# A change to a kernel

A Trainium2 kernel in Tile. Each change is traced through the code before it is run; then its result is given, and at the end why.

## The inputs

From the reference program:

~~~python
D_MODEL = 1024
BATCH = 1
SEQ = 1024
DEPTH = 1
GRID_W = 64
CTX_LEN = 256
D_MIX = D_MODEL
N_GROUPS = 4
D_GROUP = D_MIX // N_GROUPS
CONV_WIDTH = 31
FNET_HEADS = 4
FNET_HEAD_DIM = D_GROUP // FNET_HEADS
NA_HEADS = 4
NA_HEAD_DIM = D_GROUP // NA_HEADS
NA_WIN_ROWS = 8
NA_WIN_COLS = 16
NA_QBLOCK_COLS = 16
NA_KBLOCK_COLS = NA_QBLOCK_COLS + NA_WIN_COLS
SSM_GROUP_CH = 16
SSM_GROUPS = D_GROUP // SSM_GROUP_CH
SSM_STATE = 64
D_FF = 4 * D_MODEL
EPS = 1e-6
COLS_CONV = 2 * D_GROUP
COLS_FNET = D_GROUP
COLS_NA = 3 * D_GROUP
COLS_SSM = D_GROUP
IN_COLS = COLS_CONV + COLS_FNET + COLS_NA + COLS_SSM
kernel_name = "hybrid_parallel_group_dit_block"
_first_inputs = setup_inputs
_narrow_inputs = setup_inputs
~~~

The reference program's inputs, by name, type and shape:

~~~text
x: float32 [1, 1024, 1024]
c: float32 [1, 1024]
ctx: float32 [1, 256, 1024]
c_ctx: float32 [1024]
w_mod: float32 [1, 1024, 6144]
b_mod: float32 [1, 6144]
g_norm_mix: float32 [1, 1024]
w_in: float32 [1, 1024, 1792]
conv_w_dw: float32 [1, 31, 256]
conv_b_dw: float32 [1, 256]
conv_ln_g: float32 [1, 256]
conv_ln_b: float32 [1, 256]
conv_w_pw: float32 [1, 256, 256]
conv_b_pw: float32 [1, 256]
fnet_w: float32 [1, 256, 256]
fnet_b: float32 [1, 256]
na_rpb: float32 [1, 4, 15, 31]
ssm_a_re: float32 [1, 2, 16, 64]
ssm_a_im: float32 [1, 2, 16, 64]
ssm_log_dt: float32 [1, 2, 16]
ssm_b_re: float32 [1, 2, 16, 64, 16]
ssm_b_im: float32 [1, 2, 16, 64, 16]
ssm_c_re: float32 [1, 2, 16, 16, 64]
ssm_c_im: float32 [1, 2, 16, 16, 64]
ssm_d: float32 [1, 256]
ssm_w_glu: float32 [1, 256, 512]
ssm_b_glu: float32 [1, 512]
g_group: float32 [1, 1024]
w_out: float32 [1, 1024, 1024]
b_out: float32 [1, 1024]
g_norm_mlp: float32 [1, 1024]
w_ff1: float32 [1, 1024, 4096]
b_ff1: float32 [1, 4096]
w_ff2: float32 [1, 4096, 1024]
b_ff2: float32 [1, 1024]
g_final: float32 [1024]
~~~

## The kernel

This version passes the check below. Parts that the changes do not touch are left out, as marked.

~~~python
from contextlib import ExitStack
import numpy as np
import concourse.bass as bass
import concourse.tile as tile
from concourse import mybir
F32 = mybir.dt.float32
F32R = mybir.dt.float32r
I32 = mybir.dt.int32
AF = mybir.ActivationFunctionType
ALU = mybir.AluOpType
AX = mybir.AxisListType
PSUM = bass.MemoryType.PSUM
DRAM = bass.MemoryType.DRAM
P = 128
T = 1024
H = 512
TC = 256
EPS = 1e-6
MAGIC = 12582912.0
TWO_PI = 6.2831845
PI_ = 3.14159225
NQ = 190
COLS = {}
# ... lines 24 to 30 left out
NCOLS = _n
CST = {}
# ... lines 33 to 37 left out
NCST = _n
def ap(t, off, pat):
    return bass.AP(tensor=t.tensor, offset=t.offset + off, ap=[list(p) for p in pat])
def body(tc, A, out, dbg=None):
    nc = tc.nc
    V, S, G, PE, SP = nc.vector, nc.scalar, nc.gpsimd, nc.tensor, nc.sync
    dbg = dbg or {}
    es = ExitStack()
    def open_pool(name, side=None, space=None, stack=None):
        kw = dict(name=name, bufs=1)
        if space is not None:
            kw["space"] = space
        if side is not None:
            kw["side"] = side
        if space is not DRAM:
            kw["reuse_waits"] = "tile"
        return (stack or es).enter_context(tc.tile_pool(**kw))
    def tap(name, src):
        if name in dbg:
            SP.dma_start(dbg[name], src)
    const = open_pool("const", "left")
    wts = open_pool("wts", "left")
    gv = open_pool("gv", "left")
# ... lines 61 to 64 left out
    def psum_phase(**tags):
        if cur:
            cur["stack"].close()
        cur["stack"] = ExitStack()
        cur["pool"] = open_pool("psum", space=PSUM, stack=cur["stack"])
        cur["tags"] = tags
    def ps_tile(tag, name, n=512):
        return cur["pool"].tile([P, n], F32, name=name, tag=tag, bufs=cur["tags"][tag])
    def mm_tile(name="mm"):
        return ps_tile("mm", name)
    def at_tile(name="at"):
        return ps_tile("at", name)
    psum_phase(mm=2, at=4, gv=1, gn=1)
    cols = const.tile([P, NCOLS], F32, name="cols")
    SP.dma_start(cols, A["cols"])
    cst = const.tile([P, NCST], F32, name="cst")
    SP.dma_start(cst, A["cst"])
    def C(name, i=0, n=1):
        o, w = COLS[name]
        return cols[:, o + i:o + i + n]
    def K(name):
        o, w = CST[name]
        return cst[:, o:o + w]
    ident = K("ident")
    ones = const.tile([P, P], F32, name="ones")
    V.memset(ones, 1.0)
    inv256 = const.tile([P, P], F32, name="inv256")
    V.memset(inv256, 1.0 / 256)
    invc = const.tile([P, 2], F32, name="invc")
    V.memset(invc[:, 0:1], 1.0 / 1024)
    V.memset(invc[:, 1:2], 1.0 / 256)
    epsc = const.tile([P, 1], F32, name="epsc")
    V.memset(epsc, EPS)
    mod = const.tile([P, 6, 8, 2], F32, name="mod")
    gsc = const.tile([P, 8, 2], F32, name="gsc")
    gsc2 = const.tile([P, 8], F32, name="gsc2")
    gb2 = const.tile([P, 8], F32, name="gb2")
    sT = const.tile([P, 8, 32], F32, name="sT")
    V.memset(sT, 0.0)
    cc = C("cc", 0, 16)
    cth = const.tile([P, 16], F32, name="cth")
    S.activation(cth, cc, AF.Tanh, scale=0.5)
    V.scalar_tensor_tensor(sT[:, :, 0:2], cth.rearrange("p (k v) -> p k v", v=2), 1.0,
                           cc.rearrange("p (k v) -> p k v", v=2), ALU.add, ALU.mult)
    def gemv(pool, wm, n, place, pt=None):
        pg = (pt or at_tile)("pg")
# ... lines 111 to 114 left out
        rows = pool.tile([P, n], F32, name="gv_rows", tag="gv_rows", bufs=2)
        S.copy(rows, pg[:, :n])
        pc = (pt or at_tile)("pc")
# ... lines 118 to 121 left out
    def set_mod(t, k, src):
        V.tensor_scalar(mod[:, t, k, :src.shape[-1]], src, 0.5, C("b_mod", t * 8 + k), ALU.mult, ALU.add)
    def rstd_col(pool, pt, acc, n, wi):
        nb = n // P
        pa = pt("pa")
        for b in range(nb):
            PE.matmul(pa[:, b:b + 1], acc[:, b * P:(b + 1) * P], invc[:, wi:wi + 1], start=True, stop=True)
        sd = pool.tile([P, 4], F32, name="sd", tag="sd", bufs=2)
        S.activation(sd[:, :nb], pa[:, :nb], AF.Sqrt, bias=epsc)
        rc = pool.tile([P, 4], F32, name="rc", tag="rc", bufs=2)
        V.reciprocal(rc[:, :nb], sd[:, :nb])
        return rc
    def rstd_row(pt, rc, n):
        pb = pt("pb")
        for b in range(n // P):
            PE.matmul(pb[:, b * P:(b + 1) * P], rc[:, b:b + 1].to_broadcast([P, P]), ident, start=True, stop=True)
        return pb
    def rstd_bc(pool, acc, n, wi, pt):
        return rstd_row(pt, rstd_col(pool, pt, acc, n, wi), n)
    def sumsq(pool, xs, n, eng=V):
        acc = pool.tile([P, n], F32, name="acc", tag="sqa", bufs=2)
        for k in range(8):
            if k == 0:
                S.activation(acc, xs[k], AF.Square)
            else:
                sq = pool.tile([P, n], F32, name="sq", tag="nt", bufs=3)
                S.activation(sq, xs[k], AF.Square)
                eng.tensor_tensor(acc, acc, sq, ALU.add)
        return acc
    def normchunk(pool, x, n, g, sh, pb, name, tag, hpool):
        t = pool.tile([P, n], F32, name="nt", tag="nt", bufs=3)
        V.scalar_tensor_tensor(t, x, g, pb[:, :n], ALU.mult, ALU.mult)
        nb = 32 if tag == "h" else 16
        hi = hpool.tile([P, n], F32R, name=name + "h", tag=tag, bufs=nb)
        S.activation(hi, t, AF.Identity, bias=sh)
        lo = hpool.tile([P, n], F32R, name=name + "l", tag=tag, bufs=nb)
        V.scalar_tensor_tensor(lo, t, sh, hi.bitcast(F32), ALU.add, ALU.subtract)
        return hi, lo
    def modnorm(pool, acc, xs, n, gcol, scol, name, tag, hpool):
        pb = rstd_bc(pool, acc, n, 0, at_tile)
        hl_ = [normchunk(pool, xs[k], n, gcol(k), scol(k), pb, name, tag, hpool) for k in range(8)]
        return [x[0] for x in hl_], [x[1] for x in hl_]
    def load_w(src, lo_eng=None, name="w"):
        raw = wts.tile([P, 8, P], F32, name="wraw", tag="wraw", bufs=3)
        SP.dma_start(raw, src)
        hi = wts.tile([P, 8, P], F32R, name="whi", tag="whi", bufs=3)
        S.activation(hi, raw, AF.Copy)
        lo = wts.tile([P, 8, P], F32R, name="wlo", tag="wlo", bufs=3)
        (lo_eng or G).tensor_tensor(lo, raw, hi.bitcast(F32), ALU.subtract)
        return hi, lo
    def mm3(o, pairs):
        n = len(pairs)
        for i, (sh, sl, mh, ml) in enumerate(pairs):
            PE.matmul(o, sh, mh, start=i == 0, stop=False)
            PE.matmul(o, sh, ml, start=False, stop=False)
            PE.matmul(o, sl, mh, start=False, stop=i == n - 1)
    def split(dst_hi, dst_lo, src, lo_eng=None):
        S.activation(dst_hi, src, AF.Copy)
        (lo_eng or G).tensor_tensor(dst_lo, src, dst_hi.bitcast(F32), ALU.subtract)
    def group_norm_d(pool, g, src, dst):
        sq = [pool.tile([P, H], F32, name="gsq", tag="gsq", bufs=2) for _ in range(2)]
        for m in range(2):
            S.activation(sq[m], src[m], AF.Square)
        V.tensor_tensor(sq[0], sq[0], sq[1], ALU.add)
        rs = rstd_bc(pool, sq[0], H, 1, lambda name: ps_tile("gn", name))
        for m in range(2):
            V.scalar_tensor_tensor(src[m], src[m], C("g_group", 2 * g + m), rs, ALU.mult, ALU.mult)
            SP.dma_start(dst[m], src[m])
    qk_d = dram.tile([512, T], F32, name="qk_d")
    kc_d = dram.tile([256, TC], F32, name="kc_d")
    v_d = dram.tile([T, 256], F32, name="v_d")
    vc_d = dram.tile([TC, 256], F32, name="vc_d")
    u_d = dram.tile([2, P, T], F32, name="u_d")
    us_d = dram.tile([256, 8, 160], F32, name="us_d")
    kb = dram.tile([16, 16, 15, 16], F32, name="kb")
    ys_d = dram.tile([256, 8, P], F32, name="ys_d")
    yg_d = dram.tile([2, 2, P, T], F32, name="yg_d")
# ... lines 199 to 201 left out
    def load_x(hf):
        x = [p1.tile([P, 2, H], F32, name="x", tag="x", bufs=8) for _ in range(4)]
        for q in range(4):
            SP.dma_start(x[q], A["xT"][:, 2 * q:2 * q + 2, hf * H:(hf + 1) * H])
        xt.append([x[k // 2][:, k % 2, :] for k in range(8)])
    hh, hl = [[], []], [[], []]
    def norm_x(hf, pb, k):
        a_, b_ = normchunk(p1, xt[hf][k], H, gsc[:, k, 0:1], mod[:, 0, k, 0:1], pb, "x", "h", hp)
        hh[hf].append(a_)
        hl[hf].append(b_)
    pbs = []
    for hf in range(2):
        load_x(hf)
        pbs.append(rstd_bc(p1, sumsq(p1, xt[hf], H, (V, G)[hf]), H, 0, at_tile))
    FIRST = (12, 13, 8)
    cw = {}
    def load_wm(k):
        r = [p1.tile([P, 4, 256], F32, name="wm", tag="wm", bufs=3),
             wts.tile([P, 4, 256], F32, name="wm", tag="wraw", bufs=3)]
        for q in range(2):
            SP.dma_start(r[q], A["wmodA"][k][:, 4 * q:4 * q + 4, :])
        return lambda k_: r[k_ // 4][:, k_ % 4, :]
    for k in range(8):
        gemv(p1, load_wm(k), 256, lambda b, src, k=k: set_mod(b, k, src))
        V.tensor_scalar(gsc[:, k, :], mod[:, 1, k, :], 1.0, C("g_mix", k), ALU.add, ALU.mult)
        if k < 3:
            cw[FIRST[k]] = load_w(A["w_in"][FIRST[k]], V)
        for hf in range(2):
            norm_x(hf, pbs[hf], k)
    st.close()
    cts = ExitStack()
    xp = open_pool("ctxp", "left", stack=cts)
    mod_state = [0, None]
    gvp = ps_tile("gv", "gvp")
    def mods(n):
        for _ in range(n):
            i, rows = mod_state
            if i < 32:
                wm = wts.tile([P, 8, P], F32, name="wmB", tag="wraw", bufs=3)
                SP.dma_start(wm, A["wmodB"][i])
                pg = gvp[:, i % 2 * P:i % 2 * P + P]
                for k in range(8):
                    q = k % 4
                    PE.matmul(pg[32 * q:32 * q + 32, :], sT[:, k, :], wm[:, k, :], start=k < 4, stop=k >= 4,
                              skip_group_check=True)
            if rows is not None:
                t, k = divmod(i - 1, 8)
                c0 = 2 * P + 2 * (i - 1)
                PE.matmul(gvp[:, c0:c0 + 2], rows, K("sel"), start=True, stop=True, skip_group_check=True)
                if k == 7:
                    V.scalar_tensor_tensor(mod[:, 2 + t], gvp[:, c0 - 14:c0 + 2].rearrange("p (k v) -> p k v", v=2), 0.5,
                                           C("b_mod", (2 + t) * 8, 8)[:, :, None].to_broadcast([P, 8, 2]),
                                           ALU.mult, ALU.add)
            mod_state[1] = None
            if i < 32:
                mod_state[0], mod_state[1] = i + 1, gv.tile([P, P], F32, name="gv_rows", tag="gv_rows", bufs=2)
                S.copy(mod_state[1], pg)
    def x_steps(w, hf, done, tag="mm"):
        o = ps_tile(tag, "mm")
        for k in range(8):
            for i, (a_, b_) in enumerate(((w[0], hh), (w[0], hl), (w[1], hh))):
                PE.matmul(o, a_[:, k, :], b_[hf][k], start=k == 0 and i == 0, stop=k == 7 and i == 2)
                yield
        done(o)
    def x_tile(w, hf, tag="mm"):
        r = []
        for _ in x_steps(w, hf, r.append, tag):
            pass
        return r[0]
    def e2_tile(name):
        return xp.tile([P, H], F32, name=name, tag="e2", bufs=4)
    def ev_ssm(m, hf, o):
        t = e2_tile("pS").rearrange("p (j c) -> p j c", j=8)
        S.copy(t[:, ::-1, :], o.rearrange("p (c j) -> p j c", j=8))
        S.dma_start(us_d[m * P:(m + 1) * P, :, 32 + hf * 64:96 + hf * 64], t)
    def ev_k(ti, hf, o):
        t = e2_tile("kt")
        S.copy(t, o)
        S.dma_start(qk_d[(ti - 6) * P:(ti - 5) * P, hf * H:(hf + 1) * H], t)
    def ev_q(ti, hf, o):
        t = e2_tile("qt")
        S.copy(t.rearrange("p (j r c) -> p j r c", j=4, c=16), o.rearrange("p (r j c) -> p j r c", j=4, c=16))
        S.dma_start(qk_d[(ti - 6) * P:(ti - 5) * P, hf * H:(hf + 1) * H], t)
    def ev_u(ti, hf, o):
        t = e2_tile("ut")
        S.copy(t, o)
        S.dma_start(u_d[ti - 4, :, hf * H:(hf + 1) * H], t)
    ctt = []
    for k in range(8):
        ctt.append(xp.tile([P, TC], F32, name="ctt", tag="hc", bufs=16))
        SP.dma_start(ctt[k], A["ctxT"][:, k, :])
    for hf in range(2):
        for ti in FIRST:
            o = x_tile(cw[ti], hf, "gn" if ti == 8 else "mm")
            if ti >= 12:
                ev_ssm(ti - 12, hf, o)
            else:
                ev_k(ti, hf, o)
            if hf == 1:
                mods(2)
    ch, cl = modnorm(xp, sumsq(xp, ctt, TC), ctt, TC,
                     lambda k: gsc[:, k, 1:2], lambda k: mod[:, 0, k, 1:2], "c", "hc", xp)
    def c_tile(w):
        o = mm_tile()
        mm3(o[:, :TC], [(w[0][:, k, :], w[1][:, k, :], ch[k], cl[k]) for k in range(8)])
        return o
    for m in range(2):
        o = c_tile(cw[12 + m])
        pC = xp.tile([P, 8, 32], F32, name="pC", tag="pC", bufs=1)
        S.copy(pC[:, ::-1, :], o[:, :TC].rearrange("p (c j) -> p j c", j=8))
        S.dma_start(us_d[m * P:(m + 1) * P, :, 0:32], pC)
    def k_ctx(ti):
        o = c_tile(cw[ti])
        kc = xp.tile([P, TC], F32, name="kc", tag="pC", bufs=1)
        S.copy(kc, o[:, :TC])
        S.dma_start(kc_d[(ti - 8) * P:(ti - 7) * P, :], kc)
# ... lines 318 to 322 left out
    def tn(name, pool=None):
        return (pool or tp).tile([P, 16], F32, name="t_" + name)
    E_ = G
# ... lines 326 to 328 left out
    def expparts(x, pre):
# ... lines 330 to 339 left out
        ni = tp.tile([P, 16], I32, name="t_" + pre + "i")
# ... lines 341 to 343 left out
    def tt(o, a, b, op, eng=None):
        (eng or E_).tensor_tensor(o, a, b, op)
        return o
    are, aim = C("are", 0, 16), C("aim", 0, 16)
# ... lines 348 to 356 left out
    def frac(x):
        E_.tensor_scalar(kk, x, MAGIC, MAGIC, ALU.add, ALU.subtract)
        tt(x, x, kk, ALU.subtract)
# ... lines 360 to 366 left out
    S.activation(sn, tau, AF.Sin, scale=TWO_PI)
    S.activation(s2, tau, AF.Sin, scale=PI_)
    tt(cm, s2, s2, ALU.mult)
    E_.tensor_scalar(cm, cm, -2.0, 1.0, ALU.mult, ALU.mult)
    pw_r = tp.tile([P, 10, 16], F32, name="pw_r")
    pw_i = tp.tile([P, 10, 16], F32, name="pw_i")
# ... lines 373 to 393 left out
    def cmul(orr, oi, ar_, ai_, br_, bi_, shape, tg, eng, neg_i=False):
        def tmp_():
            if shape is None:
                return sp.tile([P, 2, 160], F32, name="cm", tag="ss", bufs=4).rearrange(
                    "p a b -> p (a b)")[:, :256].rearrange("p (a b) -> p a b", a=16)
            return tp.tile(shape, F32, name="cm", tag=tg, bufs=2)
# ... lines 400 to 409 left out
    def powstep(lo, n, base):
        bc = lambda t: t[:, base, None, :].to_broadcast([P, n, 16])
        cmul(pw_r[:, lo:lo + n, :], pw_i[:, lo:lo + n, :], bc(pw_r), bc(pw_i),
             pw_r[:, lo - base:lo - base + n, :], pw_i[:, lo - base:lo - base + n, :], [P, n, 16], f"pt{n}", E_)
# ... lines 414 to 417 left out
    pa_r = sp.tile([P, 10, 16], F32, name="pa_r")
    pa_i = sp.tile([P, 10, 16], F32, name="pa_i")
    pb_r = sp.tile([P, 8, 16], F32, name="pb_r")
    pb_i = sp.tile([P, 8, 16], F32, name="pb_i")
# ... lines 422 to 436 left out
    bn = [sp.tile([P, 2, 160], F32, name="bn", tag="ss", bufs=4).rearrange("p a b -> p (a b)")[:, :256]
          for _ in range(2)]
    cn = sp.tile([P, 2, 256], F32, name="cn")
# ... lines 440 to 444 left out
    bb_r = sp.tile([P, 16, 16], F32, name="bb_r")
    bb_i = sp.tile([P, 16, 16], F32, name="bb_i")
    cmul(bb_r, bb_i, bc16(zr), bc16(zi), b3(bn[0]), b3(bn[1]), None, "ss", G)
    tst.close()
    bm = sp.tile([P, 2, 16, 32], F32, name="bm")
# ... lines 450 to 452 left out
    GB = 2
    NB_ = 16 // GB
# ... lines 455 to 457 left out
    def tmp(name, w, tag):
        return sp2.tile([P, GB, w], F32, name=name, tag=tag, bufs=2)
    def tms(name, w):
        return sp.tile([P, GB, w], F32, name=name, tag="ss", bufs=4)
    cx_ = sp.tile([P, 2, GB, 240], F32, name="cx_")
    G.memset(cx_, 0.0)
    def ssm_setup(b):
# ... lines 465 to 476 left out
        ca = sp.tile([P, 2, GB, 160], F32, name="ca", tag="ca", bufs=3)
# ... lines 478 to 494 left out
        kt_ = sp.tile([32 * GB, 240], F32, name="kt_", tag="kt_", bufs=2)
# ... lines 496 to 498 left out
        tz = sp.tile([P, GB, P], F32, name="tz", tag="tz", bufs=3)
# ... lines 500 to 503 left out
        wt = sp.tile([P, GB, 2, P], F32, name="wt", tag="wt", bufs=3)
# ... lines 505 to 510 left out
    def ssm_tables(b):
        g0 = GB * b
        ph, p2 = [sp2.tile([P, GB, NQ], F32, name=n, tag=n, bufs=1) for n in ("ph", "p2")]
# ... lines 514 to 522 left out
        snt = sp2.tile([P, GB, NQ], F32, name="snt", tag="sn", bufs=2)
        cst_ = sp2.tile([P, GB, NQ], F32, name="cst_", tag="cs_", bufs=2)
        S.activation(fl(snt), fl(ph), AF.Sin, scale=-TWO_PI)
        S.activation(fl(p2), fl(ph), AF.Sin, scale=PI_)
# ... lines 527 to 529 left out
    def ssm_main(b, ca, tz, wt, snt, cst_):
        g0 = GB * b
        U = sp2.tile([P, GB, 192], F32, name="U", tag="U", bufs=2)
# ... lines 533 to 535 left out
        Ss = sp2.tile([P, 2, GB, NQ], F32, name="Ss", tag="Ss", bufs=2)
# ... lines 537 to 565 left out
        py = at_tile("py")
# ... lines 567 to 584 left out
    for hf in range(2):
# ... lines 586 to 588 left out
    for ti in (4, 5):
        w = load_w(A["w_in"][ti])
        for hf in range(2):
            ev_u(ti, hf, x_tile(w, hf))
            mods(1)
    wv = []
    for q in range(2):
        wv.append(load_w(A["w_v"][q]))
    wv = [[t.rearrange("p a b -> p (a b)").rearrange("p (k c) -> p k c", c=256) for t in w] for w in wv]
    for tb in range(10):
        o = mm_tile()
        pairs = []
        for k in range(8):
            if tb < 8:
                hf, b = divmod(tb, 4)
                a_, b_ = hh[hf][k][:, b * P:(b + 1) * P], hl[hf][k][:, b * P:(b + 1) * P]
            else:
                b = tb - 8
                a_, b_ = ch[k][:, b * P:(b + 1) * P], cl[k][:, b * P:(b + 1) * P]
            pairs.append((a_, b_, wv[k // 4][0][:, k % 4, :], wv[k // 4][1][:, k % 4, :]))
        mm3(o[:, :256], pairs)
        vt = xp.tile([P, 256], F32, name="vt", tag="vt", bufs=1)
        S.copy(vt, o[:, :256])
        if tb < 8:
            S.dma_start(v_d[tb * P:(tb + 1) * P, :], vt)
        else:
            S.dma_start(vc_d[(tb - 8) * P:(tb - 7) * P, :], vt)
    for ti in (6, 7):
        w = load_w(A["w_in"][ti])
        for hf in range(2):
            ev_q(ti, hf, x_tile(w, hf))
            mods(1)
    tap("qk", qk_d)
    tap("v", v_d)
    cts.close()
    cs = ExitStack()
    cp = open_pool("conv", "left", stack=cs)
    vs = []
    for m in range(2):
        v = cp.tile([P, T + 30], F32, name=f"cv{m}")
        V.memset(v[:, 0:15], 0.0)
        V.memset(v[:, T + 15:T + 30], 0.0)
        vs.append(v)
    wdw = cp.tile([P, 62], F32, name="wdw")
    V.tensor_scalar(wdw, C("w_dw", 0, 62), 0.5, None, ALU.mult)
    def conv_in(m):
        w = load_w(A["w_in"][2 + m])
        gth = [cp.tile([P, H], F32, name="cth", tag="csq", bufs=2) for _ in range(2)]
        for hf in range(2):
            S.activation(gth[hf], x_tile(w, hf), AF.Tanh, scale=0.5)
        w = load_w(A["w_in"][m])
        for hf in range(2):
            V.scalar_tensor_tensor(vs[m][:, 15 + hf * H:15 + (hf + 1) * H], gth[hf], 1.0, x_tile(w, hf),
                                   ALU.add, ALU.mult)
    sh = open_pool("shared", "left", stack=cs)
    ka = open_pool("keys", "left", stack=cs)
    gl = ExitStack()
    gp = open_pool("glu", "left", stack=gl)
    q4 = lambda name, dt=F32: sh.tile([P, T], dt, name=name, tag="q4", bufs=9)
    fwr = gp.tile([P, 2, 256], F32, name="fwr", tag="gsq", bufs=2)
    SP.dma_start(fwr, A["w_fnet"])
    fwh = gp.tile([P, 2, 256], F32R, name="fwh")
    fwl = gp.tile([P, 2, 256], F32R, name="fwl")
    split(fwh, fwl, fwr)
    zz = q4("zz")
    altr, z5 = zz[0:1, 0:257], zz[0:1, 512:768]
    SP.dma_start(altr, A["alt"])
    ut = [q4("fu") for _ in range(2)]
    for m in range(2):
        SP.dma_start(ut[m], u_d[m])
    dft = []
    for i in range(2):
        dft.append(q4("dft").rearrange("p (a b) -> p a b", a=4))
        SP.dma_start(dft[i], A["dft"][:, 4 * i:4 * i + 4, :])
    ue, uo = [], []
    for m in range(2):
        t = q4("eo")
        ue.append(t[:, 0:H])
        uo.append(t[:, H:T])
        V.tensor_copy(ue[m][:, 0:1], ut[m][:, 0:1])
        V.memset(uo[m][:, 0:1], 0.0)
# ... lines 670 to 675 left out
    Z = []
# ... lines 677 to 707 left out
    for m in range(2):
        pp, pq = ws[m]
        ws[m] = w = q4("ab")
        S.copy(w[:, 0:H], pp)
        S.copy(w[:, H:T], pq)
    for m in range(2):
        w = ws[m]
        a_, b_ = gp.tile([P, H], F32, name="fa", tag="gsq", bufs=2), gp.tile([P, H], F32, name="fb", tag="gsq", bufs=2)
        V.tensor_tensor(a_[:, 0:256], w[:, 0:256], w[:, 256:512], ALU.add)
        V.tensor_tensor(a_[:, 256:512], w[:, 0:256], w[:, 256:512], ALU.subtract)
        G.tensor_tensor(b_[:, 0:256], w[:, 512:768], w[:, 768:1024], ALU.add)
        V.tensor_tensor(b_[:, 256:512], w[:, 512:768], w[:, 768:1024], ALU.subtract)
        f = q4("ff")
        V.tensor_copy(f[:, 0:1], a_[:, 0:1])
        V.tensor_tensor(f[:, 1:256], a_[:, 1:256], b_[:, 0:255], ALU.subtract)
        V.tensor_copy(f[:, 256:257], b_[:, 511:512])
        V.tensor_tensor(f[:, 511:256:-1], a_[:, 257:512], b_[:, 256:511], ALU.add)
        V.tensor_copy(f[:, 512:513], a_[:, 256:257])
        G.tensor_tensor(f[:, 513:768], a_[:, 257:512], b_[:, 256:511], ALU.subtract)
        V.tensor_copy(f[:, 768:769], b_[:, 255:256])
        V.tensor_tensor(f[:, T - 1:768:-1], a_[:, 1:256], b_[:, 0:255], ALU.add)
        if m == 0:
            tap("f0", f)
        fh.append(q4("fh", F32R))
        fl_.append(q4("fl_", F32R))
        split(fh[m], fl_[m], f)
    norms = []
    for hf in range(2):
        sl = slice(hf * H, (hf + 1) * H)
        yf = q4("yf").rearrange("p (m c) -> p m c", m=2)
        for m in range(2):
            ms = slice(m * P, (m + 1) * P)
            o = at_tile("fo")
            mm3(o, [(fwh[:, k, ms], fwl[:, k, ms], fh[k][:, sl], fl_[k][:, sl]) for k in range(2)])
            S.activation(yf[:, m, :], o, AF.Identity, bias=C("b_fnet", m))
        if "y_f0" in dbg:
            SP.dma_start(dbg["y_f0"][:, sl], yf[:, 0, :])
        norms.append((1, [yf[:, m, :] for m in range(2)], [yg_d[0, m, :, sl] for m in range(2)]))
    for a_ in norms:
        group_norm_d(gp, *a_)
    h2 = lambda t: t.rearrange("p (m c) -> p m c", m=2)
    gr = h2(q4("gr"))
    SP.dma_start(gr, A["w_glu"])
    gh, glo = h2(q4("gh", F32R)), h2(q4("glo", F32R))
    split(gh, glo, gr)
    bg = gp.tile([P, 4], F32, name="bg")
    V.tensor_scalar(bg, C("b_glu", 0, 4), 0.5, None, ALU.mult)
    yv = ap(ys_d, 0, [[T, P], [P * T, 2], [1, T]])
    for hf in range(2):
        sl = slice(hf * H, (hf + 1) * H)
        ysb = h2(q4("ysb"))
        SP.dma_start(ysb, yv[:, :, sl])
        yh, yl = h2(q4("yh", F32R)), h2(q4("yl", F32R))
        split(yh, yl, ysb, V)
        ths = []
        for m in range(2):
            og, oa = at_tile("og"), at_tile("oa")
            for o, c in ((og, 2 + m), (oa, m)):
                cs_ = slice(c * P, (c + 1) * P)
                mm3(o, [(gh[:, k, cs_], glo[:, k, cs_], yh[:, k], yl[:, k]) for k in range(2)])
            th = gp.tile([P, H], F32, name="gth", tag="gth", bufs=4)
            S.activation(th, og, AF.Tanh, scale=0.5, bias=bg[:, 2 + m:3 + m])
            a1 = gp.tile([P, H], F32, name="ga", tag="gsq", bufs=2)
            S.activation(a1, oa, AF.Identity, scale=0.5, bias=bg[:, m:m + 1])
            V.scalar_tensor_tensor(th, th, 1.0, a1, ALU.add, ALU.mult)
            ths.append(th)
            if "y_sm" in dbg:
                for i in range(4):
                    SP.dma_start(dbg["y_sm"][m, :, 4 * hf + i:T:8], th[:, i * P:(i + 1) * P])
        norms.append((3, ths, [yg_d[1, m, :, sl] for m in range(2)]))
    for a_ in norms[2:]:
        group_norm_d(gp, *a_)
    vcx = ka.tile([P, 2, 256], F32, name="vcx")
    SP.dma_start(vcx, ap(vc_d, 0, [[256, P], [P * 256, 2], [1, 256]]))
    bts = []
    for jc in range(3):
        bts.append(ka.tile([P, 1024], F32, name=f"bt{jc}"))
        G.memset(bts[jc][:, 384:640], 0.0)
    JC, C0 = (0, 1, 1, 2), (0, 8, 24, 32)
    NU = 32
    heads, windows, state = {}, {}, {}
    unit = lambda n: (n // 16, n // 4 % 4, n % 4)
    def prep_bias(q):
        if q < 8:
            rh, hd = q // 4, q % 4
            windows[q] = ka.tile([P, 12, 48], F32, name="wt_", tag="wt_", bufs=2)
            SP.dma_start(windows[q], A["rpb"][hd, :, 4 - 4 * rh:16 - 4 * rh, :])
    def prep_head(q):
        rh, hd = q // 4, q % 4
        kr, kh, kl, qq = q4("kr"), q4("kh", F32R), q4("kl", F32R), q4("qq", F32R)
        qs, qr = qq[:, :H], qq[:, H:].bitcast(F32)
        for z in range(2):
            zs = slice(64 * z, 64 * z + 64)
            SP.dma_start(kr[zs, 0:768], qk_d[256 + hd * 64:256 + hd * 64 + 64, 256 * rh:256 * rh + 768])
            SP.dma_start(kr[zs, 768:T], kc_d[hd * 64:hd * 64 + 64, :])
            SP.dma_start(qr[zs, :], qk_d[hd * 64:hd * 64 + 64, rh * H:(rh + 1) * H])
        split(kh, kl, kr, V)
        S.activation(qs, qr, AF.Copy, scale=-0.125)
        V.scalar_tensor_tensor(qs[64:128], qr[64:128], -0.125, qs[64:128].bitcast(F32), ALU.mult, ALU.subtract)
        heads[q] = kh, kl, qs
    def prep_values(p, j):
        rh, pr = divmod(p, 2)
        vw = ka.tile([P, 3, P], F32, name="vw", tag="vw", bufs=4)
        for r in range(4):
            SP.dma_start(vw[32 * r:32 * r + 32],
                         ap(v_d, (rh * 256 + r * 64 + C0[j]) * 256 + pr * P, [[256, 32], [4 * 64 * 256, 3], [1, P]]))
        state["vw", p, j] = vw
    def bias(n):
        rh, hd, j = unit(n)
        jc, side = JC[j], hd % 2
        t = bts[jc][:, 640 * side:640 * side + 384].rearrange("p (r c) -> p r c", c=32)
        b0 = (16, 8, 0)[jc]
        G.tensor_tensor(t, K("colm")[:, None, jc * 32:(jc + 1) * 32].to_broadcast([P, 12, 32]),
                        windows[n // 4][:, :, b0:b0 + 32], ALU.subtract)
        G.tensor_tensor(t, t, K("rowm")[:, rh * 12:rh * 12 + 12, None].to_broadcast([P, 12, 32]), ALU.add)
# ... lines 823 to 833 left out
    NP_TAPS = 7
    accs = [None, None]
    def tap_steps(m, hf):
        if hf == 0:
            accs[m] = cp.tile([P, T], F32, name="cacc", tag="c4", bufs=2)
        o_ = hf * H
        acc = accs[m][:, o_:o_ + H]
        w = lambda k: wdw[:, m * 31 + k:m * 31 + k + 1]
        x = lambda k: vs[m][:, o_ + k:o_ + k + H]
        pacc = cp.tile([P, H], F32, name="pacc", tag="csq", bufs=2)
        S.activation(pacc, x(0), AF.Copy, scale=w(0))
        V.tensor_scalar(acc, x(NP_TAPS), w(NP_TAPS), C("b_dw", m), ALU.mult, ALU.add)
        done = 1
        for n, k in enumerate(range(NP_TAPS + 1, 31)):
            if done < NP_TAPS and done * (30 - NP_TAPS) <= n * NP_TAPS:
                t = cp.tile([P, H], F32, name="ptmp", tag="csq", bufs=2)
                S.activation(t, x(done), AF.Copy, scale=w(done))
                G.tensor_tensor(pacc, pacc, t, ALU.add)
                done += 1
            V.scalar_tensor_tensor(acc, x(k), w(k), acc, ALU.mult, ALU.add)
            yield
        assert done == NP_TAPS
        V.tensor_tensor(acc, acc, pacc, ALU.add)
        yield
    conv_in(0)
    conv_in(1)
    mods(33)
    for hf in range(2):
        for _ in tap_steps(0, hf):
            pass
# ... lines 864 to 868 left out
    psum_phase(S=2, T=1, mm=1, ch=1)
    mp = open_pool("mix", "left", stack=cs)
    csq = lambda name, dt=F32: mp.tile([P, H], dt, name=name, tag="lsq", bufs=5)
    X = [[None] * 8, [None] * 8]
    gt1 = lambda k: mod[:, 2, k, 0:1]
    gt2 = lambda k: mod[:, 5, k, 0:1]
    gb1 = const.tile([P, 8], F32, name="gb1")
    V.tensor_tensor(gb1, mod[:, 2, :, 0], C("b_out", 0, 8), ALU.mult)
    def load_res(hf):
        for q in range(4):
            x = resp[hf].tile([P, 2, H], F32, name="X", tag="X", bufs=4)
            SP.dma_start(x, A["xT"][:, 2 * q:2 * q + 2, hf * H:(hf + 1) * H])
            for i in range(2):
                k = 2 * q + i
                X[hf][k] = x[:, i, :]
                S.activation(X[hf][k], X[hf][k], AF.Identity, bias=gb1[:, k:k + 1])
    gt_ = {}
    def g_tiles(g, hf, m):
        gt_[g, hf, m] = [gt_p.tile([P, H], F32R, name=n_, tag="g", bufs=16) for n_ in ("gh", "gl")]
        return gt_[g, hf, m]
    def g_load(g, hf):
        for m in range(2):
            hi, lo = g_tiles(g, hf, m)
            raw = csq("graw")
            if g == 1:
                SP.dma_start(raw, yg_d[0, m, :, hf * H:(hf + 1) * H])
                split(hi, lo, raw)
            else:
                raw = raw.rearrange("p (i c) -> p i c", i=8)
                SP.dma_start(raw, yg_d[1, m].rearrange("p (i c) -> p i c", i=8)[:, :, 64 * hf:64 * hf + 64])
                perm = lambda t: t.rearrange("p (c i) -> p i c", i=8)
                split(perm(hi), perm(lo), raw)
    def w_steps(g, hf):
        for q in range(2):
            wh, wl = load_w(A["w_out"][2 * g + q])
            for kk in range(4):
                k = 4 * q + kk
                o = mm_tile()
                for c in range(2):
                    hi, lo = gt_[g, hf, c]
                    for i, (a_, b_) in enumerate(((wh, hi), (wh, lo), (wl, hi))):
                        PE.matmul(o, a_[:, 2 * kk + c, :], b_, start=c == 0 and i == 0, stop=c == 1 and i == 2)
                        yield
                V.scalar_tensor_tensor(X[hf][k], o, gt1(k), X[hf][k], ALU.mult, ALU.add)
    def ch_tile(name):
        return ps_tile("ch", name)
    def rstd_steps(pool, sqs, out):
        rc = rstd_col(pool, ch_tile, sqs[0], H, 1)
        yield
        out.append(rstd_row(ch_tile, rc, H))
    lnc = mp.tile([P, 4], F32, name="lnc")
    pwh = mp.tile([P, 2, 256], F32R, name="pwh")
    pwl = mp.tile([P, 2, 256], F32R, name="pwl")
    def ln_setup():
        V.tensor_scalar(lnc[:, 0:2], C("ln_g", 0, 2), 0.5, None, ALU.mult)
        V.tensor_scalar(lnc[:, 2:4], C("ln_b", 0, 2), 0.5, None, ALU.mult)
        pwr = csq("pwr").rearrange("p (k c) -> p k c", k=2)
        SP.dma_start(pwr, A["w_pw"])
        V.tensor_scalar(pwr, pwr, 0.5, None, ALU.mult)
        split(pwh, pwl, pwr)
    def ln_steps(hf):
        sl = slice(hf * H, (hf + 1) * H)
        x = [accs[m][:, sl] for m in range(2)]
        sm = csq("csm")
        V.tensor_tensor(sm, x[0], x[1], ALU.add)
        yield
        mu = ch_tile("mu")
        PE.matmul(mu, inv256, sm, start=True, stop=True)
        sqs = []
        for m in range(2):
            V.tensor_tensor(x[m], x[m], mu, ALU.subtract)
            sqs.append(csq("csq"))
            S.activation(sqs[m], x[m], AF.Square)
        V.tensor_tensor(sqs[0], sqs[0], sqs[1], ALU.add)
        yield
        r = []
        yield from rstd_steps(mp, sqs, r)
        h, l = [], []
        for m in range(2):
            V.tensor_tensor(x[m], x[m], r[0], ALU.mult)
            th = csq("cth2")
            S.activation(th, x[m], AF.Tanh, scale=lnc[:, m:m + 1], bias=lnc[:, 2 + m:3 + m])
            V.tensor_scalar(x[m], x[m], C("ln_g", m), C("ln_b", m), ALU.mult, ALU.add)
            V.scalar_tensor_tensor(x[m], th, 1.0, x[m], ALU.add, ALU.mult)
            h.append(csq("csh", F32R))
            l.append(csq("csl", F32R))
            split(h[m], l[m], x[m])
        yield
        sqs = []
        for m in range(2):
            o = ch_tile("cpw")
            ms = slice(m * P, (m + 1) * P)
            mm3(o, [(pwh[:, k, ms], pwl[:, k, ms], h[k], l[k]) for k in range(2)])
            S.activation(x[m], o, AF.Identity, bias=C("b_pw", m))
            if "y_cv" in dbg:
                SP.dma_start(dbg["y_cv"][m, :, sl], x[m])
        for m in range(2):
            sqs.append(csq("csq2"))
            S.activation(sqs[m], x[m], AF.Square)
        V.tensor_tensor(sqs[0], sqs[0], sqs[1], ALU.add)
        yield
        r = []
        yield from rstd_steps(mp, sqs, r)
        for m in range(2):
            t = csq("gt")
            V.scalar_tensor_tensor(t, x[m], C("g_group", m), r[0], ALU.mult, ALU.mult)
            a, b = g_tiles(0, hf, m)
            split(a, b, t)
        yield
    apool = open_pool("attn", "right", stack=asx)
    yna = [apool.tile([P, 4, 256], F32, name=f"yna{rh}") for rh in range(2)]
    ssq = apool.tile([P, 2, 4], F32, name="ssq")
    pT = ps_tile("T", "p_t", 1024)
    def na_steps(rh):
        y = yna[rh]
        sd = apool.tile([P, 4], F32, name="nsd", tag="nsd", bufs=2)
        rc = apool.tile([P, 4], F32, name="nrc", tag="nrc", bufs=2)
        for j in range(4):
            t = apool.tile([P, 640], F32, name="nsq", tag="ptt", bufs=2)
            S.activation(t[:, :256], y[:, j, :], AF.Square, accum_out=ssq[:, rh, j:j + 1])
        S.activation(sd, ssq[:, rh, :], AF.Sqrt, scale=1.0 / 256, bias=epsc)
        V.reciprocal(rc, sd)
        V.tensor_tensor(y, y, rc[:, :, None].to_broadcast([P, 4, 256]), ALU.mult)
        if "y_na0" in dbg:
            SP.dma_start(dbg["y_na"][rh], y)
        yield
        for m in range(2):
            o = ch_tile("nt_")
            for j in range(4):
                PE.transpose(o[:, j * P:(j + 1) * P], y[:, j, m * P:(m + 1) * P], ident)
            pv = lambda t: t.rearrange("p (r j c) -> p j r c", j=4, c=16)
            ov = o.rearrange("p (j r c) -> p j r c", j=4, c=16)
            hi, lo = g_tiles(2, rh, m)
            t = apool.tile([P, 640], F32, name="ntk", tag="ptt", bufs=2)[:, :H]
            S.activation(pv(t), ov, AF.Copy, scale=C("g_group", 4 + m))
            split(hi, lo, t, V)
        yield
    def scores(n):
# ... lines 1007 to 1009 left out
        if j == 0:
            state["st", n // 4] = apool.tile([P, 12], F32, name="st_", tag="st_", bufs=3)
# ... lines 1012 to 1014 left out
        s_ = ps_tile("S", "p_s", 1024)[:, 128 + side * 128:768 + side * 128]
# ... lines 1016 to 1019 left out
        PE.matmul(sl_, q_, kv(kh), start=True, stop=False, skip_group_check=True)
        PE.matmul(sl_, q_, kv(kl), start=False, stop=True, skip_group_check=True)
        PE.matmul(sx, q_, kh[:, 768:], start=True, stop=False, skip_group_check=True)
        PE.matmul(sx, q_, kl[:, 768:], start=False, stop=True, skip_group_check=True)
        pr_ = apool.tile([P, 640], F32, name="pr_", tag="pr_", bufs=2)
        V.tensor_tensor_reduce(pr_, s_, bts[jc][:, 384 * side:384 * side + 640], scale=1.0, scalar=1e30, op0=ALU.add,
                               op1=ALU.min, accum_out=st_[:, j:j + 1])
        S.activation(pr_, pr_, AF.Exp, scale=-1.0, bias=st_[:, j:j + 1], accum_out=st_[:, 4 + j:5 + j])
# ... lines 1028 to 1034 left out
    def transposes(n):
        pr_ = state["p", n]
        for i in range(5):
            PE.transpose(pT[:, i * P:(i + 1) * P], pr_[:, i * P:(i + 1) * P], ident)
        ptt = apool.tile([P, 640], F32, name="ptt", tag="ptt", bufs=2)
        S.copy(ptt, pT[:, :640])
        state["t", n] = ptt
    def values(n):
        rh, hd, j = unit(n)
        po, ptt, vw = pT[:, 640:896], state["t", n], state["vw", n // 8, j]
        h_ = 64 * (hd % 2)
        for i in range(5):
            ii = i if hd % 2 == 0 else (i - 2) % 5
            rv = vw[:, ii, h_:h_ + 64] if ii < 3 else vcx[:, ii - 3, hd * 64:hd * 64 + 64]
            PE.matmul(po[:, j * 64:j * 64 + 64], ptt[:, i * P:(i + 1) * P], rv,
                      start=i == 0, stop=i == 4, skip_group_check=True)
        if hd % 2 == 1 and n + 8 < NU:
            prep_values(n // 8 + 1, j)
        if j == 3:
            st_ = state["st", n // 4]
            V.reciprocal(st_[:, 8:12], st_[:, 4:8])
            V.tensor_tensor(yna[rh][:, :, hd * 64:hd * 64 + 64], po.rearrange("p (j c) -> p j c", j=4),
                            st_[:, 8:12, None].to_broadcast([P, 4, 64]), ALU.mult)
    def bulk_steps():
        yield from w_steps(3, 0)
        yield from w_steps(1, 0)
        yield from w_steps(2, 0)
        yield from w_steps(0, 0)
    def taps():
        for hf in range(2):
            yield from tap_steps(1, hf)
    bulk, tps = bulk_steps(), taps()
    chains = {0: ln_steps(0), 1: ln_steps(1), 2: na_steps(0)}
    LN0, LN1, NA0, TAPS = 14, 22, 17, 3
    FILL, START = 6, 4
    def fill(n, it=bulk):
        for _ in range(n):
            next(it, None)
    with tc.manual_schedule(engines={mybir.EngineType.PE}):
# ... lines 1074 to 1079 left out
        for n in range(NU):
            fill(TAPS, tps)
            transposes(n)
            if n + 2 < NU:
# ... lines 1084 to 1088 left out
            if n == 19:
                for g in (3, 1):
                    g_load(g, 1)
            for i, at in enumerate((LN0, LN1, NA0)):
                if n >= at:
                    next(chains[i], None)
        values(NU - 1)
        for i in range(3):
            fill(100, chains[i])
        fill(1000)
    V.scalar_tensor_tensor(gsc2, mod[:, 4, :, 0], 1.0, C("g_mlp", 0, 8), ALU.add, ALU.mult)
    V.tensor_tensor(gb2, mod[:, 5, :, 0], C("b_ff2", 0, 8), ALU.mult)
    for _ in na_steps(1):
        pass
    asx.close()
    cs.close()
    psum_phase(mm=3, at=5)
    resp.append(open_pool("res1", "left"))
    load_res(1)
    nrm = open_pool("nrm", "right")
    hm0 = open_pool("hm0", "right")
    mods_of = lambda hf, pool, tag: modnorm(nrm, sumsq(nrm, X[hf], H), X[hf], H, lambda k: gsc2[:, k:k + 1], lambda k: mod[:, 3, k, 0:1],
                                            "m", tag, pool)
    nh, nl = [None, None], [None, None]
    def mid_norm(hf, pool, tag):
        nh[hf], nl[hf] = mods_of(hf, pool, tag)
        for k in range(8):
            V.tensor_scalar(X[hf][k], X[hf][k], gb2[:, k:k + 1], None, ALU.add)
    ORDER = (6, 7, 2, 3, 0, 1, 4, 5)
    def w_part(o, w, cs_, first, last):
        for c in cs_:
            hi, lo = gt_[c // 2, 1, c % 2]
            PE.matmul(o, w[0][:, c, :], hi, start=first and c == cs_[0], stop=False)
            PE.matmul(o, w[0][:, c, :], lo, start=False, stop=False)
            PE.matmul(o, w[1][:, c, :], hi, start=False, stop=last and c == cs_[-1])
    def w_close(k, o):
        V.scalar_tensor_tensor(X[1][k], o, gt1(k), X[1][k], ALU.mult, ALU.add)
    held = []
# ... lines 1127 to 1143 left out
    NB = 4
    NBLK = 32 // NB
    acc = [nrm.tile([P, H], F32, name="acc", tag="sqa", bufs=2) for hf in range(2)]
    def ff1(fi, hf, w):
        o = mm_tile()
        mm3(o, [(w[0][:, k, :], w[1][:, k, :], nh[hf][k], nl[hf][k]) for k in range(8)])
        r = fin.tile([P, H], F32, name="fr", tag="fr", bufs=4)
        S.activation(r, o, AF.Relu, bias=C("b_ff1", fi))
        q = fin.tile([P, H], F32, name="fq", tag="fr", bufs=4)
        G.tensor_tensor(q, r, r, ALU.mult)
        a = fin.tile([P, H], F32R, name="fhi", tag="fh", bufs=22)
        b = fin.tile([P, H], F32R, name="flo", tag="fh", bufs=22)
        S.activation(a, q, AF.Copy)
        V.tensor_tensor(b, q, a.bitcast(F32), ALU.subtract)
        return a, b
    def ff2(k, hf, w, hid, last):
        o = at_tile("f2")
        mm3(o, [(w[0][:, NB * (k % 2) + f, :], w[1][:, NB * (k % 2) + f, :], *hid[f, hf]) for f in range(NB)])
        x = X[hf][k]
        V.scalar_tensor_tensor(x, o, gt2(k), x, ALU.mult, ALU.add)
        if last:
            if k == 0:
                S.activation(acc[hf], x, AF.Square)
            else:
                sq = nrm.tile([P, H], F32, name="sq", tag="nt", bufs=3)
                S.activation(sq, x, AF.Square)
                V.tensor_tensor(acc[hf], acc[hf], sq, ALU.add)
    def halves(split_, n, load, step):
        if split_:
            for hf in range(2):
                for i in range(n):
                    step(i, hf, load_w(load(i)))
        else:
            for i in range(n):
                w = load_w(load(i))
                for hf in range(2):
                    step(i, hf, w)
    for blk in range(NBLK):
        hid = {}
        def step1(f, hf, w):
            hid[f, hf] = ff1(blk * NB + f, hf, w)
        def step2(k2, hf, w):
            for k in (2 * k2, 2 * k2 + 1):
                ff2(k, hf, w, hid, blk == NBLK - 1)
            if blk == NBLK - 1 and k2 == 3:
                final(hf)
        def final(hf):
            pb = rstd_bc(nrm, acc[hf], H, 0, at_tile)
            for k in range(8):
                x = X[hf][k]
                V.scalar_tensor_tensor(x, x, C("g_final", k), pb, ALU.mult, ALU.mult)
                SP.dma_start(out[:, k, hf * H:(hf + 1) * H], x)
# ... lines 1196 to 1199 left out
def _colv(v):
    return np.ascontiguousarray(v.reshape(-1, P).T)
def ssm_d(d):
    o = np.zeros((2, 2, 32, 8), np.float32)
    o[:, :, :16] = d.reshape(8, 2, 16).transpose(1, 2, 0)
    return o.reshape(P, 8)
def prep(inp):
    a = {k: np.asarray(v) for k, v in inp.items()}
    A = {}
# ... lines 1209 to 1211 left out
    wm = a["w_mod"][0].reshape(8, P, 6, 8, P)
# ... lines 1213 to 1245 left out
    A = {k: np.ascontiguousarray(v, dtype=np.float32) for k, v in A.items()}
# ... lines 1247 to 1260 left out
    sel = np.zeros((P, 2))
# ... lines 1262 to 1288 left out
def kernel(**inputs):
    import concourse.bacc as bacc
    from concourse.bass_utils import run_bass_kernel_spmd
    A = prep(inputs)
    nc = bacc.Bacc("TRN2", target_bir_lowering=False, num_devices=1)
    aps = {k: nc.dram_tensor("in_" + k, v.shape, F32, kind="ExternalInput").ap() for k, v in A.items()}
    out = nc.dram_tensor("out_0", (P, 8, T), F32, kind="ExternalOutput").ap()
    with tile.TileContext(nc, schedule_with_timeline_sim=True) as tc:
        body(tc, aps, out)
    r = run_bass_kernel_spmd(nc, [{"in_" + k: v for k, v in A.items()}], core_ids=[0])
    o = np.asarray(r.results[0]["out_0"])
    return np.ascontiguousarray(o.transpose(2, 1, 0).reshape(1, T, 1024))
~~~

## The check

Each version is built for the chip and then run in the instruction-level simulator with its race detector on. The run must end, and the outputs must be finite and agree with the reference within bounds. A version can fail by a data race, a semaphore race, a deadlock, NaN or inf, wrong values, a read of memory that it has not written, or a refusal by the build. The simulator fills memory that was never written with NaN and refuses most reads of bytes that still belong to an earlier tile. Tile gives a tile its slot at its first write; tiles of one tag take their slots in the order in which the code first writes them, while other ready work may be reordered; a deadlock over slots is found when the kernel is built. The race detector takes semaphore waits and drains, with what follows from them, as order. Queue order serves between TensorE's matmuls and transposes, except in the row-tile case below; on another engine it does not order a compute instruction's write after an earlier compute instruction's read, whatever the distance. It also counts as data races, when nothing orders them, two engines on one PSUM bank and 32-partition quadrant, reads included; two matmuls from different row tiles of one tiling mode into one bank and quadrant; and two Pool instructions in which different Q7 cores both read or both write the same 16 partitions, the cores being counted from each operand's start partition. A wait on an engine's compute instruction covers its earlier compute instructions. Most reads of SBUF or PSUM bytes last written under another tensor's name are refused, padding included.

## Change 1, to the kernel above

~~~diff
--- before.py
+++ after.py
@@ -232,11 +232,12 @@
     cts = ExitStack()
     xp = open_pool("ctxp", "left", stack=cts)
     mod_state = [0, None]
+    MODS = 16
     gvp = ps_tile("gv", "gvp")
     def mods(n):
         for _ in range(n):
             i, rows = mod_state
-            if i < 32:
+            if i < MODS:
                 wm = wts.tile([P, 8, P], F32, name="wmB", tag="wraw", bufs=3)
                 SP.dma_start(wm, A["wmodB"][i])
                 pg = gvp[:, i % 2 * P:i % 2 * P + P]
@@ -253,7 +254,7 @@
                                            C("b_mod", (2 + t) * 8, 8)[:, :, None].to_broadcast([P, 8, 2]),
                                            ALU.mult, ALU.add)
             mod_state[1] = None
-            if i < 32:
+            if i < MODS:
                 mod_state[0], mod_state[1] = i + 1, gv.tile([P, P], F32, name="gv_rows", tag="gv_rows", bufs=2)
                 S.copy(mod_state[1], pg)
     def x_steps(w, hf, done, tag="mm"):
@@ -279,7 +280,7 @@
         S.copy(t, o)
         S.dma_start(qk_d[(ti - 6) * P:(ti - 5) * P, hf * H:(hf + 1) * H], t)
     def ev_q(ti, hf, o):
-        t = e2_tile("qt")
+        t = qt_[ti][:, hf * H:(hf + 1) * H]
         S.copy(t.rearrange("p (j r c) -> p j r c", j=4, c=16), o.rearrange("p (r j c) -> p j r c", j=4, c=16))
         S.dma_start(qk_d[(ti - 6) * P:(ti - 5) * P, hf * H:(hf + 1) * H], t)
     def ev_u(ti, hf, o):
@@ -613,12 +614,6 @@
             S.dma_start(v_d[tb * P:(tb + 1) * P, :], vt)
         else:
             S.dma_start(vc_d[(tb - 8) * P:(tb - 7) * P, :], vt)
-    for ti in (6, 7):
-        w = load_w(A["w_in"][ti])
-        for hf in range(2):
-            ev_q(ti, hf, x_tile(w, hf))
-            mods(1)
-    tap("qk", qk_d)
     tap("v", v_d)
     cts.close()
     cs = ExitStack()
@@ -645,6 +640,49 @@
     gl = ExitStack()
     gp = open_pool("glu", "left", stack=gl)
     q4 = lambda name, dt=F32: sh.tile([P, T], dt, name=name, tag="q4", bufs=9)
+    conv_in(0)
+    conv_in(1)
+    qt_ = {}
+    for ti in (6, 7):
+        qt_[ti] = q4("qt")
+        w = load_w(A["w_in"][ti])
+        for hf in range(2):
+            ev_q(ti, hf, x_tile(w, hf))
+            mods(1)
+    tap("qk", qk_d)
+    norms = []
+    h2 = lambda t: t.rearrange("p (m c) -> p m c", m=2)
+    gr = h2(q4("gr"))
+    SP.dma_start(gr, A["w_glu"])
+    gh, glo = h2(q4("gh", F32R)), h2(q4("glo", F32R))
+    split(gh, glo, gr)
+    bg = gp.tile([P, 4], F32, name="bg")
+    V.tensor_scalar(bg, C("b_glu", 0, 4), 0.5, None, ALU.mult)
+    yv = ap(ys_d, 0, [[T, P], [P * T, 2], [1, T]])
+    for hf in range(2):
+        sl = slice(hf * H, (hf + 1) * H)
+        ysb = h2(q4("ysb"))
+        SP.dma_start(ysb, yv[:, :, sl])
+        yh, yl = h2(q4("yh", F32R)), h2(q4("yl", F32R))
+        split(yh, yl, ysb, V)
+        ths = []
+        for m in range(2):
+            og, oa = at_tile("og"), at_tile("oa")
+            for o, c in ((og, 2 + m), (oa, m)):
+                cs_ = slice(c * P, (c + 1) * P)
+                mm3(o, [(gh[:, k, cs_], glo[:, k, cs_], yh[:, k], yl[:, k]) for k in range(2)])
+            th = gp.tile([P, H], F32, name="gth", tag="gth", bufs=4)
+            S.activation(th, og, AF.Tanh, scale=0.5, bias=bg[:, 2 + m:3 + m])
+            a1 = gp.tile([P, H], F32, name="ga", tag="gsq", bufs=2)
+            S.activation(a1, oa, AF.Identity, scale=0.5, bias=bg[:, m:m + 1])
+            V.scalar_tensor_tensor(th, th, 1.0, a1, ALU.add, ALU.mult)
+            ths.append(th)
+            if "y_sm" in dbg:
+                for i in range(4):
+                    SP.dma_start(dbg["y_sm"][m, :, 4 * hf + i:T:8], th[:, i * P:(i + 1) * P])
+        norms.append((3, ths, [yg_d[1, m, :, sl] for m in range(2)]))
+    for a_ in norms:
+        group_norm_d(gp, *a_)
     fwr = gp.tile([P, 2, 256], F32, name="fwr", tag="gsq", bufs=2)
     SP.dma_start(fwr, A["w_fnet"])
     fwh = gp.tile([P, 2, 256], F32R, name="fwh")
@@ -731,7 +769,6 @@
         fh.append(q4("fh", F32R))
         fl_.append(q4("fl_", F32R))
         split(fh[m], fl_[m], f)
-    norms = []
     for hf in range(2):
         sl = slice(hf * H, (hf + 1) * H)
         yf = q4("yf").rearrange("p (m c) -> p m c", m=2)
@@ -743,38 +780,6 @@
         if "y_f0" in dbg:
             SP.dma_start(dbg["y_f0"][:, sl], yf[:, 0, :])
         norms.append((1, [yf[:, m, :] for m in range(2)], [yg_d[0, m, :, sl] for m in range(2)]))
-    for a_ in norms:
-        group_norm_d(gp, *a_)
-    h2 = lambda t: t.rearrange("p (m c) -> p m c", m=2)
-    gr = h2(q4("gr"))
-    SP.dma_start(gr, A["w_glu"])
-    gh, glo = h2(q4("gh", F32R)), h2(q4("glo", F32R))
-    split(gh, glo, gr)
-    bg = gp.tile([P, 4], F32, name="bg")
-    V.tensor_scalar(bg, C("b_glu", 0, 4), 0.5, None, ALU.mult)
-    yv = ap(ys_d, 0, [[T, P], [P * T, 2], [1, T]])
-    for hf in range(2):
-        sl = slice(hf * H, (hf + 1) * H)
-        ysb = h2(q4("ysb"))
-        SP.dma_start(ysb, yv[:, :, sl])
-        yh, yl = h2(q4("yh", F32R)), h2(q4("yl", F32R))
-        split(yh, yl, ysb, V)
-        ths = []
-        for m in range(2):
-            og, oa = at_tile("og"), at_tile("oa")
-            for o, c in ((og, 2 + m), (oa, m)):
-                cs_ = slice(c * P, (c + 1) * P)
-                mm3(o, [(gh[:, k, cs_], glo[:, k, cs_], yh[:, k], yl[:, k]) for k in range(2)])
-            th = gp.tile([P, H], F32, name="gth", tag="gth", bufs=4)
-            S.activation(th, og, AF.Tanh, scale=0.5, bias=bg[:, 2 + m:3 + m])
-            a1 = gp.tile([P, H], F32, name="ga", tag="gsq", bufs=2)
-            S.activation(a1, oa, AF.Identity, scale=0.5, bias=bg[:, m:m + 1])
-            V.scalar_tensor_tensor(th, th, 1.0, a1, ALU.add, ALU.mult)
-            ths.append(th)
-            if "y_sm" in dbg:
-                for i in range(4):
-                    SP.dma_start(dbg["y_sm"][m, :, 4 * hf + i:T:8], th[:, i * P:(i + 1) * P])
-        norms.append((3, ths, [yg_d[1, m, :, sl] for m in range(2)]))
     for a_ in norms[2:]:
         group_norm_d(gp, *a_)
     vcx = ka.tile([P, 2, 256], F32, name="vcx")
@@ -855,9 +860,7 @@
         assert done == NP_TAPS
         V.tensor_tensor(acc, acc, pacc, ALU.add)
         yield
-    conv_in(0)
-    conv_in(1)
-    mods(33)
+    mods(1)
     for hf in range(2):
         for _ in tap_steps(0, hf):
             pass
@@ -1063,9 +1066,32 @@
     def taps():
         for hf in range(2):
             yield from tap_steps(1, hf)
+    def mod_steps():
+        for i in range(mod_state[0], 32, 2):
+            wm = []
+            for q in range(2):
+                wm.append(wts.tile([P, 8, P], F32, name="wmB", tag="wraw", bufs=3))
+                SP.dma_start(wm[q], A["wmodB"][i + q])
+            yield
+            pg = ch_tile("pg")
+            rows = []
+            for q in range(2):
+                for k in range(8):
+                    c = k % 4
+                    PE.matmul(pg[32 * c:32 * c + 32, q * P:(q + 1) * P], sT[:, k, :], wm[q][:, k, :], start=k < 4,
+                              stop=k >= 4, skip_group_check=True)
+                rows.append(gv.tile([P, P], F32, name="gv_rows", tag="gv_rows", bufs=2))
+                S.copy(rows[q], pg[:, q * P:(q + 1) * P])
+            yield
+            pc = ch_tile("pc")
+            for q in range(2):
+                PE.matmul(pc[:, 2 * q:2 * q + 2], rows[q], K("sel"), start=True, stop=True)
+            t, k = divmod(i, 8)
+            V.scalar_tensor_tensor(mod[:, 2 + t, k:k + 2], pc[:, 0:4].rearrange("p (k v) -> p k v", v=2), 0.5,
+                                   C("b_mod", (2 + t) * 8 + k, 2)[:, :, None].to_broadcast([P, 2, 2]), ALU.mult, ALU.add)
     bulk, tps = bulk_steps(), taps()
-    chains = {0: ln_steps(0), 1: ln_steps(1), 2: na_steps(0)}
-    LN0, LN1, NA0, TAPS = 14, 22, 17, 3
+    chains = {0: ln_steps(0), 1: ln_steps(1), 2: na_steps(0), 3: mod_steps()}
+    LN0, LN1, NA0, MOD, TAPS = 14, 22, 17, 2, 3
     FILL, START = 6, 4
     def fill(n, it=bulk):
         for _ in range(n):
@@ -1089,11 +1115,11 @@
             if n == 19:
                 for g in (3, 1):
                     g_load(g, 1)
-            for i, at in enumerate((LN0, LN1, NA0)):
+            for i, at in enumerate((LN0, LN1, NA0, MOD)):
                 if n >= at:
                     next(chains[i], None)
         values(NU - 1)
-        for i in range(3):
+        for i in range(4):
             fill(100, chains[i])
         fill(1000)
     V.scalar_tensor_tensor(gsc2, mod[:, 4, :, 0], 1.0, C("g_mlp", 0, 8), ALU.add, ALU.mult)
~~~

### Trace

1. The diff in order.
 - `MODS = 16` limits `mods` to weight blocks 0 to 15 (tags `wraw`, `gv_rows`, tile `gvp`).
 - `ev_q` writes into `qt_[ti]`, halves of a `q4` tile, instead of an `e2` tile.
 - The loop over `(6, 7)` leaves the `ctxp` section.
 - After pool `glu` opens come `conv_in(0)`, `conv_in(1)`, the q loop, the GLU block and its group norms. FNet follows.
 - `norms = []` moves up, and the old GLU block and norm loop go.
 - `conv_in` and `mods(33)` before the taps become `mods(1)`.
 - `mod_steps` is new (tags `wraw`, `ch`, `gv_rows`), run as chain 3 from `n = 2`. The drain loop covers four chains.

2. Does the q loop find its operands after `cts.close()`? `x_steps` reads `w`, `hh`, `hl` and a `ps_tile`. `conv_in` used the same ones at a later point in the old code, so they are still live here. `ctxp` supplied only the old `e2` tile. `qt_` is a local that `ev_q` looks up when called, and the first call follows `qt_ = {}`. For hf=0 the destination is columns 0:512, for hf=1 512:1024; each rearranges as j=4, r=8, c=16, which makes 512. The DMA reads exactly the half just written. Rows `(ti - 6) * P` are 0 and 128, as before. `prep_head` reads `qk_d` later, so the DRAM tile dependency stands.

3. `q4` has nine slots. The new first writes are qt6, qt7, gr, gh, glo, then ysb, yh, yl twice: 11 tiles. While hf=0 runs, at most eight are live. At hf=1, ysb takes the ninth; yh and yl need gr's or qt's slot, whose last readers (the `split`, the q DMAs) are earlier in the code. FNet's tiles then come after every GLU read of gh, glo, yh and yl. No demand precedes the release it needs. FNet itself begins with no outside tile needed later, because the GLU results live in `gth`.

4. `gth` has four slots: 2 hf × 2 m = 4 tiles, held until the group norms, then free. `gsq` has two: ga is consumed by the next `scalar_tensor_tensor`; the norm takes two and finishes both; `fwr` comes afterwards and dies at its `split`. Is any norm lost or doubled? At `for a_ in norms:` the list holds two entries of group 3. FNet appends two of group 1, and `for a_ in norms[2:]` takes exactly those. Each of the four `yg_d` regions is written once, and the yf tiles stay live as before.

5. Is `ys_d` written before the earlier read? Its writers are in the partly hidden `ssm_main`; the loop that calls it is also left out. Its tables and pools belong to the section before `ctxp` closes, and the printed lines between the old and new places show no SSM call. Lines 670 to 675 and 677 to 707 cannot be read, so this is not settled by print, though nothing points at them.

6. `conv_in` moves ahead of FNet. Tag `csq` has two slots and `conv_in` holds two `gth`; m=1 reuses them after m=0's last `scalar_tensor_tensor`. `vs` is padded by memset before. `pacc` in `tap_steps` comes later, and a tap reads only `vs` and `wdw`. This closes on the order of the lines.

7. How many `mods` trips are there? FIRST with hf=1 gives 3 × 2 = 6, `(4, 5)` gives 4, `(6, 7)` gives 4, the last `mods(1)` one: 15 printed. Seventeen are needed: sixteen blocks and one flush of block 15. Lines 586 to 588 follow a printed `for hf in range(2):`, where tile 9 has to be projected as well; one trip per half would give exactly 17. Those lines are left out, so the count rests partly on them. With 17 or more, the trip at i=16 has rows pending: `divmod(15, 8)` is (1, 7), and `mod[:, 3]` is written. Extra trips do nothing, and `mod_state[0]` stays 16.

8. `mod_steps` by hand. The generator reads `mod_state[0]` at its first `next`, n=2: i = 16, 18, …, 30. i=16 gives (2, 0), so `mod[:, 4, 0:2]`; i=22 gives (2, 6); i=24 gives (3, 0), `mod[:, 5, 0:2]`; i=30 gives (3, 6). All of `mod` 4 and 5 is covered. The bias columns `(2 + t) * 8 + k`, two wide, match. The output is [P,2,2], as are `pc[:, 0:4]` and the broadcast; one PSUM input only, legal for VectorE. Three phases over eight trips make 17 calls, n=2 to 18; the fill of 100 would finish any remainder. `gsc2`, `gb2` and `gt2` read them only after that. `gb1` and `gt1` read `mod[:, 2]`, complete from block 7.

9. PSUM bits in `pg`: q=0 writes columns 0:128, k=0..3 starting quadrants 0..3 and k=4..7 adding. q=1 then starts in the same bank. The PSUM page of the Trainium skill says such a start clears the bits of the whole bank in its quadrants, not the data. q=0's sums are complete by then, so nothing is lost. `pc` has two single-matmul groups, equally safe. Each matmul contracts all 128 partitions, so no two row tiles meet. The ACT copy of q=0 and the q=1 matmuls share the bank; they are accesses to one tile, which get same-bank waits.

10. `ch` has one buffer. Does a chain hold it across a yield? `pg` is copied out before its yield, `pc` is read in the same segment. In `ln_steps`, `mu` and `r[0]` are read before the next yield; `rstd_col`'s `pa` is consumed by the Sqrt ahead of the yield; `na_steps` copies its transposes out at once. So interleaving from n=14 onward never asks for a slot whose release comes later in PE's manual order.

11. `wraw` has three slots, and `wm[0]`, `wm[1]` stay held over one yield, until the next n. In between, `w_steps` may call `load_w`, once per 24 matmul steps; FILL = 6 suggests at most one call there (the fill lines are hidden). That takes the third slot, freed by its ACT and Pool reads, whose `whi`/`wlo` slots depend on matmuls already earlier in PE order. A second call in the gap would reuse that slot, and 24 steps separate two calls. `gv_rows` takes two of two; the next pair is first written after the `pc` matmuls read the first.

12. New operands: `rows[q]` is fp32 [128,128] against `K("sel")` [128,2], and `sT[:, k, :]` gives 32 output partitions at 0, 32, 64, 96. All are forms `mods` already uses. All rows of each 128-column half of `pg[:, 0:256]` are written before its copy, so no NaN enters. SBUF gains no tag or buffer.

13. Weighing: no fault appears in the printed lines. The riskiest new access is the pair of `wraw` tiles held across a yield under manual PE order, closed by the third slot, which the ACT and Pool reads of `load_w` free. The hidden trip count of `mods` and the hidden SSM writes leave some doubt. The forecast is that the version passes.

Verdict before the run: it passes the check (chance of passing: 85 in 100).

### Result

The version passed the check.

## Why change 1 passed

A near version deadlocked:

~~~text
DeadlockException: Deadlock detected!
Tile kl_4559 (needed by I-4568, InstTensorTensor from kernel.py::180) is waiting for a slot of tag 'q4' of pool 'shared' (bufs=9); all of that tag's slots are held by kh_4087, kh_4310, kh_4558, kl_4088, kl_4311, kr_4557, qq_4089, qq_4312, qq_4560.
Tile pa_4522 (needed by I-4523, InstMatmult from kernel.py::128) is waiting for a slot of tag 'ch' of pool 'psum' (bufs=1); all of that tag's slots are held by pg_4458.
[cut]
~~~

From that version to this one:

~~~diff
--- before.py
+++ after.py
@@ -1084,9 +1084,9 @@
                 S.copy(rows[q], pg[:, q * P:(q + 1) * P])
             yield
+            pc = ch_tile("pc")
             for q in range(2):
-                PE.matmul(pg[:, 2 * P + 2 * q:2 * P + 2 * q + 2], rows[q], K("sel"), start=True, stop=True,
-                          skip_group_check=True)
+                PE.matmul(pc[:, 2 * q:2 * q + 2], rows[q], K("sel"), start=True, stop=True)
             t, k = divmod(i, 8)
-            V.scalar_tensor_tensor(mod[:, 2 + t, k:k + 2], pg[:, 2 * P:2 * P + 4].rearrange("p (k v) -> p k v", v=2), 0.5,
+            V.scalar_tensor_tensor(mod[:, 2 + t, k:k + 2], pc[:, 0:4].rearrange("p (k v) -> p k v", v=2), 0.5,
                                    C("b_mod", (2 + t) * 8 + k, 2)[:, :, None].to_broadcast([P, 2, 2]), ALU.mult, ALU.add)
     bulk, tps = bulk_steps(), taps()
~~~

The easiest place to break is tag `ch`, which has one slot (`psum_phase(S=2, T=1, mm=1, ch=1)`) shared by four interleaved chains whose PE order is fixed by `manual_schedule`. In that order a `ch` tile's last use must not be, or depend on, PE work placed behind another chain's first write of the tag.

In `mod_steps`, `pg` is last read by `S.copy(rows[q], ...)` before its `yield`. What crosses the yield is `rows`, in SBUF. `pc = ch_tile("pc")` then takes the slot, and its VectorE read comes before the next yield.

The near version wrote the `sel` products into `pg[:, 2 * P + ...]` after the yield, so `pg` kept the slot across it. The message says so: `pa_4522` waits for tag `ch`, held by `pg_4458`. By count, the `pg` phases fall at n=3, 5, ..., 17. `ln_steps(0)` starts at n=14, takes `mu` at n=15 and `pa` at n=16. Chain 3 runs last within each n, so a `pg` taken at n=15 stands in front of `pa` at n=16, while its release needs matmuls placed behind `pa` on PE. Which trip `pg_4458` belongs to is likely this one; the message does not say. The `kl_4559` wait on `q4` is likely a consequence of the stalled PE. The slot rule comes from the check and the message, the single slot from the code.

On a chip. No chip run of this version is shown, and a pass in the simulator leaves that open.

The trace in hindsight. Step 10 decided it, asking whether a chain holds `ch` across a yield and closing it for each chain.

One side statement is false. Step 6, "a tap reads only `vs` and `wdw`": `tap_steps` also reads `C("b_dw", m)` and its own accumulators. Step 4's count holds if a region is what one norm entry writes: four entries, each writing one half of both planes of its group, once.

Steps 5 and 7 rested on left-out lines, and step 11 partly on a guess from `FILL = 6`. The pass settles for this build that no `wraw` or `q4` deadlock occurs. It also settles that `ys_d` and the `mod` values served correctly. It does not show the exact hidden trip count.

To carry over. When a generator joins chains interleaved in a manual PE order and shares a one-slot PSUM tag, check at every `yield` that its tile of that tag has already had its last use, later matmuls into it included.
